# A change to a kernel

A Trainium2 kernel in Tile. Each change is traced through the code before it is run; then its result is given, and at the end why.

## The inputs

From the reference program:

~~~python
D_MODEL = 1024
BATCH = 1
SEQ = 128
DEPTH = 2
DEC_BATCH = 1
DEC_SEQ = 256
PAST_LEN = 128
GRID_W = 64
N_DIR = 2
D_MIX = D_MODEL
GROUP_W = D_MIX // 4
HEAD_DIM = 64
N_HEADS_G = GROUP_W // HEAD_DIM
D_FF = 4 * D_MODEL
MOD_CH = 6
NORM_EPS = 1e-6
LB_FLOOR = 1e-30
RW_LORA_W = 16
RW_LORA_A = 16
RW_LORA_G = 32
RW_GN_EPS = 64e-5
RW_COLS = 3 * GROUP_W + N_DIR * RW_LORA_W + N_DIR * RW_LORA_A + RW_LORA_G
RW_SPLITS = [GROUP_W, 2 * GROUP_W, 3 * GROUP_W, 3 * GROUP_W + N_DIR * RW_LORA_W,
             3 * GROUP_W + N_DIR * RW_LORA_W + N_DIR * RW_LORA_A]
HG_CHUNK = 16
HG_COLS = 5 * GROUP_W
SSD_GROUPS = 2
SSD_STATE = 128
SSD_CHUNK = 64
SS_CONV_CH = GROUP_W + 2 * SSD_GROUPS * SSD_STATE
SS_COLS = GROUP_W + SS_CONV_CH + N_DIR * N_HEADS_G
LRU_C = 8.0
LR_COLS = 2 * GROUP_W
CONV_W = 4
CONV_PAD_L = 2
CONV_PAD_R = 1
P_IN = RW_COLS + HG_COLS + SS_COLS + LR_COLS
kernel_name = 'hybrid_bidir_recurrent_diffusion_step'
_first_inputs = setup_inputs
~~~

The reference program's inputs, by name, type and shape:

~~~text
x_prompt: float32 [1, 128, 1024]
x_sample: float32 [1, 256, 1024]
state_rwkv: float32 [1, 2, 2, 4, 64, 64]
state_hgrn: float32 [1, 2, 2, 4, 64, 64]
state_ssd: float32 [1, 2, 2, 4, 64, 128]
state_lru: float32 [1, 2, 2, 256]
c: float32 [1, 1024]
c_ctx: float32 [1024]
mod_w: float32 [2, 1024, 6144]
mod_b: float32 [2, 6144]
norm_g: float32 [2, 4, 1024]
w_in: float32 [2, 1024, 3688]
w_out: float32 [2, 1024, 1024]
rw_mu: float32 [2, 864]
rw_w0: float32 [2, 2, 256]
rw_w2: float32 [2, 2, 16, 256]
rw_a0: float32 [2, 2, 256]
rw_a2: float32 [2, 2, 16, 256]
rw_g2: float32 [2, 32, 256]
rw_kk: float32 [2, 256]
rw_ka: float32 [2, 256]
rw_rk: float32 [2, 4, 64]
rw_ln_w: float32 [2, 256]
rw_ln_b: float32 [2, 256]
hg_lb: float32 [2, 2, 256]
hg_norm: float32 [2, 256]
ss_conv_w: float32 [2, 4, 768]
ss_conv_b: float32 [2, 768]
ss_dt_bias: float32 [2, 2, 4]
ss_A_log: float32 [2, 2, 4]
ss_D: float32 [2, 4]
ss_norm: float32 [2, 256]
lr_conv_w: float32 [2, 4, 256]
lr_conv_b: float32 [2, 256]
lr_wa: float32 [2, 2, 4, 64, 64]
lr_ba: float32 [2, 2, 256]
lr_wx: float32 [2, 2, 4, 64, 64]
lr_bx: float32 [2, 2, 256]
lr_lam: float32 [2, 2, 256]
mlp_w1: float32 [2, 1024, 4096]
mlp_w2: float32 [2, 4096, 1024]
~~~

## The kernel

This version passes the check below. Parts that the changes do not touch are left out, as marked.

~~~python
import math
from contextlib import ExitStack, contextmanager
import numpy as np
import concourse.bass as bass
import concourse.tile as tile
from concourse import mybir
from concourse._compat import with_exitstack
F32 = mybir.dt.float32
F32R = mybir.dt.float32r
I32 = mybir.dt.int32
AF = mybir.ActivationFunctionType
OP = mybir.AluOpType
AX = mybir.AxisListType
PSUM = bass.MemoryType.PSUM
L = 2
D = 1024
NCTX, NLAT, NT = 128, 256, 384
KT = D // 128
NFF = 32
EPS = 1e-6
GN_EPS = 64e-5
DECAY = math.exp(-0.5)
GELU_C = math.sqrt(2.0 / math.pi)
GAP = 386
NSTASH, HELD, MW = 7, 3, 4
RIGHT = ("hgrn", "ssd", "lru")
WORK = 112 + 60
RATE = {"left": 112, "right": 50, "tail": 1}
PSTEP = 4
FIRST, PEND, MEND = 12, 0.86, 1.0
ORD, RUSH = 9, 102
EARLY, LATE = (((0, 1), (0, 2)), ((1, 1), (1, 2))), (((1, 0),), ())
FRESH = 2
CONV = tuple(range(17, 23)) + (25, 26)
TOK = (0, 130, 258)
LEVELS = (1, 2, 4, 8, 16, 32)
RW0, HG0, SS0, LR0 = 0, 864, 2144, 3176
def _tile_columns():
    r = lambda a, n=128: list(range(a, a + n))
    t = [r(RW0 + 768, 96) + r(SS0 + 1024, 8)]
    t += [r(RW0 + 256), r(RW0 + 384), r(RW0), r(RW0 + 128), r(RW0 + 512), r(RW0 + 640)]
    for p in range(2):
        for part in (2, 3, 0, 1, 4):
            t.append(r(HG0 + part * 256 + p * 128))
    t += [r(SS0 + 256 + 128 * i) for i in range(6)] + [r(SS0 + 128 * i) for i in range(2)]
    t += [r(LR0 + 256 + 128 * i) for i in range(2)] + [r(LR0 + 128 * i) for i in range(2)]
    return t
COLS = _tile_columns()
NTILE = len(COLS)
GROUPS = ("rwkv", "hgrn", "ssd", "lru")
T_HG, T_SS, T_LR = 7, 17, 25
_r = sum((list(range(*{"hgrn": (T_HG, T_SS), "ssd": (T_SS, T_LR), "lru": (T_LR, NTILE)}[k])) for k in RIGHT), [])
ORDER = [0, 1, 3, 5] + _r[:ORD] + [2, 4, 6] + _r[ORD:]
def _constants():
    p = np.arange(128)[:, None]
    j = np.arange(128)[None, :]
    hp, s = p // 64, p % 64
    hj, t = j // 64, j % 64
    same = hp == hj
    c = {}
    c["ident"] = p == j
    c["stack"] = s == np.arange(64)[None, :]
    c["bd"] = same
    c["ones"] = np.ones((128, 128))
    c["le"] = p <= j
    c["ge"] = p >= j
    t = np.arange(64)[None, :]
    c["fm"] = np.concatenate([s < t, s <= t], axis=1)
    c["bm"] = np.concatenate([s > t, s >= t], axis=1)
    up, down = (s % 2 == 0) & (t == s + 1), (s % 2 == 1) & (t == s - 1)
    c["f1"], c["b1"] = -1.0 * np.concatenate([down, up], axis=1), -1.0 * np.concatenate([up, down], axis=1)
    for h in LEVELS:
        block = s // (2 * h) == t // (2 * h)
        if h > 1:
            c[f"wf{h}"] = block & ((s // h) % 2 == 1) & ((t // h) % 2 == 0)
            c[f"wb{h}"] = block & ((s // h) % 2 == 0) & ((t // h) % 2 == 1)
        c[f"a{h}"] = block & (s // h != t // h)
    q = np.arange(128)[:, None]
    c["mix"] = np.concatenate([q < 88, q < 48, q < 8], axis=1)
    return {k: np.asarray(v, np.float32) for k, v in c.items()}
CONST = _constants()
COFF = {}
_o = 0
for _k, _v in CONST.items():
    COFF[_k] = (_o, _v.shape[1])
    _o += _v.shape[1]
NCONST = _o
POFF = {}
_o = 0
for _k, _n in (("mu", 7), ("w0", 4), ("a0", 4), ("kk", 2), ("ka", 2), ("rk", 2), ("lnw", 2), ("lnb", 2),
               ("hgn", 2), ("ssn", 2), ("scw", 24), ("scb", 6), ("lcw", 8), ("lcb", 2), ("g1", 8), ("g2", 8),
               ("ba", 4), ("bx", 4), ("lam", 4), ("lb", 4), ("alog", 8), ("dtb", 8), ("dd", 256)):
    POFF[_k] = (_o, _n)
    _o += _n
NPAR = _o
def layout(i):
    a = {k: np.asarray(v) for k, v in i.items()}
    o = {}
    o["xp"], o["xs"] = a["x_prompt"].reshape(NCTX, D), a["x_sample"].reshape(NLAT, D)
    cc = np.stack([a["c_ctx"].reshape(D), a["c"].reshape(D)])
    cv = np.zeros((128, KT, 32), np.float32)
    cv[:, :, :2] = cc.reshape(2, KT, 128).transpose(2, 1, 0)
    o["cond"] = cv
    o["mod_w"], o["mod_b"], o["norm_g"] = a["mod_w"], a["mod_b"], a["norm_g"]
    w = np.zeros((L, NTILE, 128, KT, 128), np.float32)
    for n, cols in enumerate(COLS):
        w[:, n, :, :, :len(cols)] = a["w_in"][:, :, cols].reshape(L, KT, 128, len(cols)).transpose(0, 2, 1, 3)
    o["win"] = w.reshape(L, NTILE, 128, KT * 128)
    o["wout"] = a["w_out"].reshape(L, KT, 128, D)
    o["w1"] = np.ascontiguousarray(
        a["mlp_w1"].reshape(L, KT, 128, NFF, 128).transpose(0, 3, 2, 1, 4)).reshape(L, NFF, 128, KT * 128)
    o["w2"] = a["mlp_w2"].reshape(L, NFF, 128, D)
    lora = np.zeros((L, 128, 2, 256), np.float32)
# ... lines 114 to 126 left out
    def put(nm, v):
        off, n = POFF[nm]
        par[:, :, off:off + n] = v
# ... lines 130 to 156 left out
OUTS = {"yp": (NCTX, D), "ys": (NLAT, D), "n_rw": (128, L, 2, 2, 64), "n_hg": (128, L, 2, 2, 64),
        "n_ss": (128, L, 2, 256), "n_lr": (128, L, 2, 2)}
def returned(r):
    rw = r["n_rw"].reshape(2, 64, L, 2, 2, 64).transpose(2, 3, 4, 0, 5, 1).reshape(1, L, 2, 4, 64, 64)
    hg = r["n_hg"].reshape(2, 64, L, 2, 2, 64).transpose(2, 3, 4, 0, 1, 5).reshape(1, L, 2, 4, 64, 64)
    ss = r["n_ss"].transpose(1, 2, 3, 0).reshape(1, L, 2, 4, 64, 128)
    lr = r["n_lr"].transpose(1, 2, 3, 0).reshape(1, L, 2, 256)
    return (r["yp"].reshape(1, NCTX, D), r["ys"].reshape(1, NLAT, D),
            *(np.ascontiguousarray(v) for v in (rw, hg, ss, lr)))
def finished(flow):
    try:
        while True:
            next(flow)
    except StopIteration as e:
        return e.value
class Trunk:
    def __init__(self, ctx, tc, a, o):
        self.ctx, self.tc, self.nc, self.a, self.o = ctx, tc, tc.nc, a, o
        nc = tc.nc
        self.T, self.V, self.S, self.G = nc.tensor, nc.vector, nc.scalar, nc.gpsimd
        pool = lambda name, **k: ctx.enter_context(tc.tile_pool(name=name, **k))
        self.keep = pool("keep", bufs=1)
        self.lay = pool("lay", bufs=1)
        self.wts = pool("wts", bufs=2)
        self.hp = pool("hp", bufs=1)
        self.tiny = pool("tiny", bufs=3)
        self.ps = pool("ps", bufs=2, space=PSUM)
        self.n = 0
    def name(self, s):
        self.n += 1
        return f"{s}_{self.n}"
    BANKS = {"pj": 2, "md": 1, "r0": 1, "r1": 1, "r2": 1, "h": 2}
    def bank(self, tag=None):
        tag = tag or self.lane
        return self.ps.tile([128, 512], F32, tag=tag, bufs=self.BANKS[tag], name=self.name(tag))
    def small(self, n, tag, dt=F32, bufs=None):
        k = {} if bufs is None else {"bufs": bufs}
        return self.tiny.tile([128, n], dt, tag=tag, name=self.name(tag), **k)
    def c(self, nm):
        o, n = COFF[nm]
        return self.cst[:, o:o + n]
    def p(self, nm, i=None, n=1):
        o, w = POFF[nm]
        if i is None:
            return self.par[self.l][:, o:o + w]
        return self.par[self.l][:, o + i:o + i + n]
    def rsqrt(self, m, n, tag):
        V = self.V
        b = self.small(n, tag + "b", I32)
        y = self.small(n, tag + "y")
        mh = self.small(n, tag + "m")
        t = self.small(n, tag + "t")
        V.tensor_scalar(b, m.bitcast(I32), 1, None, op0=OP.logical_shift_right)
        V.tensor_scalar(y.bitcast(I32), b, -1.0, float(0x5F3759DF), op0=OP.mult, op1=OP.add)
        V.tensor_scalar(mh, m, -0.5, None, op0=OP.mult)
        for _ in range(3):
            if n == 1:
                V.scalar_tensor_tensor(t, y, mh, y, op0=OP.mult, op1=OP.mult)
            else:
                V.tensor_mul(t, y, y)
                V.tensor_mul(t, t, mh)
            V.scalar_tensor_tensor(y, t, 1.5, y, op0=OP.add, op1=OP.mult)
        return y
    def start(self):
        nc, a = self.nc, self.a
        self.cst = self.keep.tile([128, NCONST], F32, name="cst")
        nc.sync.dma_start(self.c("ident"), a["cst"][:, 0:128])
        self.par = [self.keep.tile([128, NPAR], F32, name=f"par{l}") for l in range(L)]
        self.csil = self.keep.tile([128, KT, 32], F32, name="csil")
        cond = self.lay.tile([128, KT, 32], F32, tag="row", name="cond")
        nc.sync.dma_start(cond, a["cond"])
        self.home = [a["xp"], a["xs"][0:128], a["xs"][128:256]]
        sg = self.lay.tile([128, KT, 32], F32, tag="mb", name="condsg")
        self.S.activation(sg, cond, AF.Sigmoid)
        self.V.tensor_mul(self.csil, cond, sg)
        self.onec = self.c("ones")[:, 0:1]
        h = self.begin()
        self.reset = self.keep.tile([128, NT], F32, name="reset")
        self.G.memset(self.reset, 1.0)
        self.G.memset(self.reset.rearrange("p (c t) -> p c t", t=64)[:, :, 0], 0.0)
        return h
    def begin(self):
        nc, a, V, T = self.nc, self.a, self.V, self.T
        h = self.split_buffers()
        scale, sh = (self.lay.tile([128, KT, 2], F32, tag=t, name=self.name(t)) for t in ("scale", "sh"))
        W, nk = D // 2, KT // 2
        with self.tc.tile_pool(name="first", bufs=1) as pool, self.tc.tile_pool(name=self.name("np"), bufs=2) as self.np:
            ws, mbs, xs = [], [], []
            for f in range(2):
                for k in range(KT):
                    w = pool.tile([128, 2, W], F32, tag=f"w{f}_{k}", name=self.name("w"))
                    src = a["mod_w"][0, k * 128:k * 128 + 128, W * f:]
                    nc.sync.dma_start(w, bass.AP(tensor=src.tensor, offset=src.offset, ap=[[6 * D, 128], [D, 2], [1, W]]))
                    ws.append(w)
                    if f == 0 and k == 0:
                        for l in range(L):
                            nc.sync.dma_start(self.par[l], a["par"][l])
                    if f == 0 and k % 2 and k < 7:
                        t = k // 2
                        x = pool.tile([128, D], F32, tag=f"x{t}", name=self.name("x"))
                        nc.sync.dma_start(x, self.home[t])
                        xs.append(x)
                    if k == 5:
                        mb = self.np.tile([64, W], F32, tag="mb", name=self.name("mb"))
                        src = a["mod_b"][0]
                        nc.sync.dma_start(mb, bass.AP(tensor=src.tensor, offset=src.offset + W * f,
                                                      ap=[[D, 2], [0, 32], [1, W]]))
                        mbs.append(mb)
            banks = {t: [self.bank(b) for b in bs] for t, bs in enumerate((("r0", "r1"), ("r2", "h"), ("h", "md")))}
            self.parameters()
            for t in range(3):
                self.turn_over(xs[t], banks[t])
            for f in range(2):
                ps = self.bank("pj")
                for k in range(KT):
                    for i in range(2):
                        T.matmul(ps[32 * i:32 * i + 32, :W], self.csil[:, k, :], ws[f * KT + k][:, i, :],
                                 start=k == 0, stop=k == KT - 1)
                row = self.np.tile([64, W], F32, tag="row", name=self.name("row"))
                V.tensor_add(row, ps[0:64, :W], mbs[f])
                pt = self.bank("pj")
                for q in range(nk):
                    T.transpose(pt[:, q * 64:q * 64 + 64], row[:, q * 128:q * 128 + 128], self.c("ident")[0:64, 0:64])
                v = pt[:, 0:64 * nk].rearrange("p (q i r) -> p q i r", q=nk, i=2)
                ks = slice(nk * f, nk * f + nk)
                self.S.activation(sh[:, ks, :], v[:, :, 0, 0:2], AF.Copy)
                off = POFF["g1"][0] + nk * f
                V.scalar_tensor_tensor(scale[:, ks, :], v[:, :, 1, 0:2], 1.0,
                                       self.par[0][:, off:off + nk, None].to_broadcast([128, nk, 2]), op0=OP.add, op1=OP.mult)
                for t in range(3):
                    self.modulate(t, ks, banks[t], *h, scale, sh)
        return h
    def state(self, nm, sh):
        t = self.mp.tile([128] + sh, F32, tag=nm, name=self.name(nm))
        self.nc.sync.dma_start(t, self.a[nm][:, self.l])
        return t
    def unit(self, src, pool=None, bufs=2, engine=None):
        raw = self.wts.tile([128, 1024], F32, tag="raw", name=self.name("raw"), bufs=2)
        self.nc.sync.dma_start(raw, src)
        return self.split_tile(pool or self.wts, "w", raw, 1024, bufs, engine)
    def rows_steps(self, w, h, last=None):
        ps = self.bank("pj")
        (whi, wlo), (hhi, hlo) = w, h
        steps = [(w, x, k) for k in range(KT) for w, x in ((whi, hhi), (whi, hlo), (wlo, hhi))]
        cuts = [lambda v: v]
        if last is not None:
            others = slice(0, 3, 2) if last == 1 else slice(0, 2)
            cuts = [lambda v, s=s: v.rearrange("p (t c) -> p t c", t=3)[:, s, :] for s in (others, slice(last, last + 1))]
        for cut in cuts:
            out = cut(ps[:, :NT])
            for i, (w, x, k) in enumerate(steps):
                self.T.matmul(out, w[:, k * 128:k * 128 + 128], cut(x[:, k, :]), start=i == 0, stop=i == 3 * KT - 1)
                if cut is cuts[-1] and i % PSTEP == PSTEP - 1 and i < 3 * KT - 1:
                    yield
        return ps
    def rows_by_tokens(self, w, h, last):
        return finished(self.rows_steps(w, h, last))
    def projection(self, l, n, h):
        early = l and n in ORDER[:FRESH]
        w = self.unit(self.a["win"][l, n], engine=self.G if early else None)
        ps = yield from self.rows_steps(w, h, 2 if early else None)
        t = self.stash.tile([128, GAP + 3], F32, tag="st", name=self.name("st"), bufs=NSTASH)
        if n in CONV:
            for c0, c1 in ((0, 2), (130, 132), (388, 389)):
                self.G.memset(t[:, c0:c1], 0.0)
            self.S.activation(t[:, 2:130], ps[:, :128], AF.Copy)
            self.S.activation(t[:, 132:388], ps[:, 128:NT], AF.Copy)
        else:
            self.S.activation(t[:, :NT], ps[:, :NT], AF.Copy)
        self.made[n] = t
        self.turns.append(n)
        yield
    def tokens_by_cols(self, acc, w, x, t, first, last):
        (whi, wlo), (xh, xl) = w, x
        s = slice(t * 128, t * 128 + 128)
        for a, ww, st, sp in ((xh, whi, first, False), (xh, wlo, False, False), (xl, whi, False, last)):
            for n in range(2):
                self.T.matmul(acc[n], a[:, s], ww[:, n * 512:n * 512 + 512], start=st, stop=sp)
    def accumulate(self, acc, parts, first, held=0, pool=None):
        n = len(parts) - held
        for i, (src, x) in enumerate(parts[:n]):
            w = self.unit(src)
            for t in range(3):
                self.tokens_by_cols(acc[t], w, x, t, first and i == 0, False)
        kept = [(self.unit(src, *((pool, held - 2) if i < held - 2 else ())), x) for i, (src, x) in enumerate(parts[n:])]
        def finish(t):
            for i, (w, x) in enumerate(kept):
                self.tokens_by_cols(acc[t], w, x, t, first and i + n == 0, i == held - 1)
            return acc[t]
        return finish
    def modulation(self, l, g, hold, pool, bank="md"):
        nc, a = self.nc, self.a
        ps = self.bank(bank)
        mb = self.lay.tile([128, 512], F32, tag="mb", name=self.name("mb"))
        src = a["mod_b"][l]
        nc.sync.dma_start(mb, bass.AP(tensor=src.tensor, offset=src.offset + 2048 * g,
                                      ap=[[512, 4], [0, 32], [1, 512]]))
        for k in range(KT):
            w = []
            for j in range(4):
                w.append(pool.tile([128, 512], F32, tag="mw", name=self.name("mw"), bufs=MW))
                c = 2048 * g + 512 * j
                nc.sync.dma_start(w[j], a["mod_w"][l, k * 128:k * 128 + 128, c:c + 512])
            for j in range(4):
                self.T.matmul(ps[32 * j:32 * j + 32, :], self.csil[:, k, :], w[j], start=k == 0, stop=k == KT - 1)
            if k < KT - 1:
                yield
        row = self.lay.tile([128, 512], F32, tag="row", name=self.name("row"))
        self.V.tensor_add(row, ps, mb)
        def put(nm, t, j):
            hold[nm] = self.tc.dram_tile([2, D], F32, name=self.name(nm))
            for jj in range(2):
                nc.sync.dma_start(hold[nm][:, 512 * jj:512 * jj + 512], t[32 * (j + jj):32 * (j + jj) + 2, :])
        def scaled(nm, j, gi, plus):
            gp = self.lay.tile([128, 512], F32, tag="mb", name=self.name("gp"))
            src = a["norm_g"][l, gi]
            r = slice(32 * j, 32 * j + 64)
            nc.sync.dma_start(gp[r, :], bass.AP(tensor=src.tensor, offset=src.offset, ap=[[512, 2], [0, 32], [1, 512]]))
            self.V.scalar_tensor_tensor(gp[r, :], row[r, :], plus, gp[r, :], op0=OP.add, op1=OP.mult)
            put(nm, gp, j)
# ... lines 377 to 386 left out
    def inverse_rms(self, halves):
        acc = self.small(2, "nacc", bufs=6)
        for i, v in enumerate(halves):
            junk = self.np.tile([128, 512], F32, tag="junk", name=self.name("junk"), bufs=1)
            self.S.activation(junk, v, AF.Square, scale=1.0 / 32, accum_out=acc[:, i:i + 1])
        V = self.V
        m, mh, y, t = (self.small(1, n, bufs=6) for n in ("nm", "nh", "ny", "nt"))
        V.tensor_scalar(m, acc[:, 0:1], EPS, None, op0=OP.add)
        self.S.activation(y, acc[:, 1:2], AF.Sqrt, bias=m)
        V.tensor_scalar(mh, acc[:, 1:2], m, -0.5, op0=OP.add, op1=OP.mult)
        V.reciprocal(y, y)
        V.scalar_tensor_tensor(t, y, mh, y, op0=OP.mult, op1=OP.mult)
        V.scalar_tensor_tensor(y, t, 1.5, y, op0=OP.add, op1=OP.mult)
        return y
    def split_buffers(self):
        return tuple(self.hp.tile([128, KT, NT], F32R, tag=t, name=self.name(t)) for t in ("hhi", "hlo"))
    def turn_over(self, x, banks):
        r = self.inverse_rms([x[:, 512 * n:512 * n + 512] for n in range(2)])
        diag = self.np.tile([128, 128], F32, tag="diag", name=self.name("diag"))
        self.V.tensor_scalar(diag, self.c("ident"), r, None, op0=OP.mult)
        for k in range(KT):
            c = slice(k % 4 * 128, k % 4 * 128 + 128)
            self.T.matmul(banks[k // 4][:, c], x[:, k * 128:k * 128 + 128], diag, start=True, stop=True)
    def modulate(self, t, ks, banks, hhi, hlo, scale, sh):
        j = 0 if t == 0 else 1
        s = slice(t * 128, t * 128 + 128)
        h = self.np.tile([128, ks.stop - ks.start, 128], F32, tag="h", name=self.name("h"), bufs=3)
        for k in range(ks.start, ks.stop):
            pt = banks[k // 4][:, k % 4 * 128:k % 4 * 128 + 128]
            self.S.activation(hhi[:, k, s], pt, AF.Identity, bias=sh[:, k, j:j + 1], scale=scale[:, k, j:j + 1])
            self.V.tensor_scalar(h[:, k - ks.start, :], pt, scale[:, k, j:j + 1], sh[:, k, j:j + 1], op0=OP.mult, op1=OP.add)
        self.V.tensor_sub(hlo[:, ks, s], h, hhi[:, ks, s].bitcast(F32))
    def prenorm(self, x, t, pt, hhi, hlo, scale, sh):
        j = 0 if t == 0 else 1
        halves = [x[:, 512 * q:512 * q + 512] for q in range(2)]
        for q in range(2):
            pick = self.c("ident")[0:16, 8 * j + 4 * q:8 * j + 4 * q + 4, None].to_broadcast([16, 4, 128])
            self.T.matmul(pt[q], sh, pick, start=True, stop=False)
        xs = []
        for q in range(2):
            xs.append(self.np.tile([128, 512], F32, tag=f"xs{q}", name=self.name("xs"), bufs=1))
            (self.G if q else self.V).tensor_mul(xs[q], halves[q], scale[:, j, 512 * q:512 * q + 512])
        r = self.inverse_rms(halves)
        diag = self.np.tile([128, 128], F32, tag="diag", name=self.name("diag"))
        self.V.tensor_scalar(diag, self.c("ident"), r, None, op0=OP.mult)
        s = slice(t * 128, t * 128 + 128)
        for q in range(2):
            for i in range(4):
                c = slice(i * 128, i * 128 + 128)
                self.T.matmul(pt[q][:, c], xs[q][:, c], diag, start=False, stop=i == 3)
            k = slice(4 * q, 4 * q + 4)
            v = pt[q].rearrange("p (k t) -> p k t", k=4)
            self.S.activation(hhi[:, k, s], v, AF.Copy)
            self.V.tensor_sub(hlo[:, k, s], v, hhi[:, k, s].bitcast(F32))
    def postnorm(self, x, acc, gate, t):
        j = 0 if t == 0 else 1
        ys = []
        for n in range(2):
            y = self.np.tile([128, 512], F32, tag="pn", name=self.name("pn"), bufs=3)
            self.V.tensor_mul(y, acc[n], gate[:, j, 512 * n:512 * n + 512])
            ys.append(y)
        r = self.inverse_rms(acc)
        for n in range(2):
            v = x[:, 512 * n:512 * n + 512]
            self.V.scalar_tensor_tensor(v, ys[n], r, v, op0=OP.mult, op1=OP.add)
    def acc_banks(self, tags):
        return [[self.bank(b) for b in bs] for bs in tags]
    def split_tile(self, pool, tag, v, n, bufs=1, engine=None):
        hi = pool.tile([128, n], F32R, tag=tag + "h", name=self.name(tag + "h"), bufs=bufs)
        lo = pool.tile([128, n], F32R, tag=tag + "l", name=self.name(tag + "l"), bufs=bufs)
        self.S.activation(hi, v, AF.Copy)
        (engine or self.V).tensor_sub(lo, v, hi.bitcast(F32))
        return hi, lo
    def mlp(self, l, h, fp, held, pool, tags):
        a, acc = self.a, None
        for half in range(2):
            parts = []
            for f in range(NFF // 2):
# ... lines 465 to 467 left out
                r = fp.tile([128, NT], F32, tag="relu", name=self.name("relu"), bufs=2)
                self.S.activation(r, ps[:, :NT], AF.Relu)
                self.V.tensor_mul(r, r, r)
                parts.append((a["w2"][l, n], self.split_tile(fp, f"f{f}", r, NT)))
            acc = acc or self.acc_banks(tags)
            finish = self.accumulate(acc, parts, half == 0, half * held, pool)
        return finish
    @contextmanager
    def residual(self, gate, then, order, side="left", bufs=3):
        nc = self.nc
        rows = lambda v: bass.AP(tensor=v.tensor, offset=v.offset, ap=[[0, 128], [D, 2], [1, D]])
        with self.tc.tile_pool(name=self.name("np"), bufs=2, side=side, reuse_waits="tile") as self.np:
            home, queue, x = self.home, list(order), {}
            def load():
                t = queue.pop(0)
                x[t] = self.np.tile([128, D], F32, tag="x", name=self.name("x"), bufs=bufs)
                nc.sync.dma_start(x[t], home[t])
            for _ in range(bufs):
                load()
            g = self.np.tile([128, 2, D], F32, tag="gate", name=self.name("gate"), bufs=1)
            nc.sync.dma_start(g, rows(gate))
            if then:
                self.home = [self.tc.dram_tile([128, D], F32, name=self.name("xd")) for t in range(3)]
                h = self.split_buffers()
                scale = self.np.tile([128, 2, D], F32, tag="scale", name=self.name("scale"), bufs=1)
                nc.sync.dma_start(scale, rows(then[1]))
                sh = self.np.tile([2 * KT, 128], F32, tag="sh", name=self.name("sh"), bufs=1)
                nc.sync.dma_start(sh, then[0].rearrange("j (k c) -> (j k) c", c=128))
            else:
                self.home, h = [self.o["yp"], self.o["ys"][0:128], self.o["ys"][128:256]], None
            def step(t, acc, tags):
                self.postnorm(x[t], acc, g, t)
                for c in [slice(0, D)] if then else [slice(0, 512), slice(512, D)]:
                    nc.sync.dma_start(self.home[t][:, c], x[t][:, c])
                if then:
                    self.prenorm(x[t], t, [self.bank(b) for b in tags], *h, scale, sh)
                if queue:
                    load()
            yield step, h
    def layer(self, l, h):
        self.l = l
        self.lora = None
        pool = lambda nm, side="left": self.tc.tile_pool(name=f"{nm}{l}", bufs=1, side=side, reuse_waits="tile")
        with pool("mo") as self.mo:
            h = self.mixers(l, h)
        with pool("ff") as fp, pool("kf", "right") as kf:
            tags = ("r0", "r1"), ("r2", "h"), ("h", "md")
            finish = self.mlp(l, h, fp, HELD, kf, tags)
            then = None
            if l + 1 < L:
                self.l, n = l + 1, self.mods[l + 1]
                then = n["sh1"], n["sc1"]
            with self.residual(self.mods[l]["g2"], then, range(3), bufs=2) as (step, h):
                for t in range(3):
                    step(t, finish(t), tags[t])
        return h
    def run(self):
        self.mods = [{} for _ in range(L)]
        h = self.start()
        for l in range(L):
            h = self.layer(l, h)
    def softplus(self, x, n, tag):
        V = self.V
        y, t, q = (self.small(n, tag + k) for k in ("y", "t", "q"))
        V.tensor_scalar(t, x, -1.0, None, op0=OP.mult)
        V.tensor_tensor(t, t, x, op=OP.max)
        self.S.activation(y, t, AF.Exp, scale=-1.0)
        V.tensor_scalar(t, y, 2.0, None, op0=OP.add)
        V.reciprocal(t, t)
# ... lines 537 to 541 left out
        V.scalar_tensor_tensor(q, q, 1.0, y, op0=OP.add, op1=OP.mult)
        V.tensor_scalar(t, x, 0.0, None, op0=OP.max)
        V.scalar_tensor_tensor(q, q, 2.0, t, op0=OP.mult, op1=OP.add)
        return q
    def parameters(self):
        V, S = self.V, self.S
        keep = lambda n, nm: self.keep.tile([128, n], F32, name=nm)
        par = lambda l, nm: self.par[l][:, POFF[nm][0]:POFF[nm][0] + POFF[nm][1]]
        self.spn, self.aneg, self.kab = [], [], []
        for l in range(L):
            x = self.small(4, "px")
            V.tensor_scalar(x, par(l, "lam"), -1.0, None, op0=OP.mult)
            t = keep(4, f"spn{l}")
            V.tensor_scalar(t, self.softplus(x, 4, "sp"), -8.0, None, op0=OP.mult)
            self.spn.append(t)
            t = keep(8, f"aneg{l}")
            S.activation(t, par(l, "alog"), AF.Exp)
            V.tensor_scalar(t, t, -1.0, None, op0=OP.mult)
            self.aneg.append(t)
            t = keep(2, f"kab{l}")
            V.tensor_scalar(t, par(l, "ka"), -1.0, 1.0, op0=OP.mult, op1=OP.add)
            self.kab.append(t)
        mx, tot, cum = self.small(4, "lbm"), self.small(4, "lbt"), self.small(4, "lbc")
        V.tensor_tensor(mx, par(0, "lb"), par(1, "lb"), op=OP.max)
        e = []
        for l in range(L):
            t = self.small(4, "lbe", bufs=L)
            V.tensor_sub(t, par(l, "lb"), mx)
            S.activation(t, t, AF.Exp)
# ... lines 571 to 577 left out
        for l in range(L):
            if l:
                V.tensor_add(cum, cum, e[l])
            f, o = keep(4, f"lbf{l}"), keep(4, f"lbo{l}")
            V.tensor_sub(f, cum, e[0])
            V.tensor_scalar(o, f, -1.0, 1.0, op0=OP.mult, op1=OP.add)
# ... lines 584 to 586 left out
    def mt(self, shape, tag, bufs=1, dt=F32):
        return self.mp.tile(shape, dt, tag=tag, name=self.name(tag), bufs=bufs)
    def conv(self, x, w, b, out):
        self.S.activation(out, x[:, 0:GAP], AF.Identity, bias=b, scale=w[0])
        for j in range(1, 4):
            self.V.scalar_tensor_tensor(out, x[:, j:j + GAP], w[j], out, op0=OP.mult, op1=OP.add)
    def lru(self, l):
        V, S, T = self.V, self.S, self.T
        self.lane = "h"
        lrw = self.mt([128, 1024], "lrw")
        self.nc.sync.dma_start(lrw, self.a["lrw"][l])
        s0 = self.state("s_lr", [2, 2])
        xc = self.mt([128, 2, GAP], "lxc")
        for hf in range(2):
            self.conv((yield from self.need(T_LR + hf)), [self.p("lcw", 2 * j + hf) for j in range(4)], self.p("lcb", hf), xc[:, hf, :])
        yb = out = self.mo.tile([128, 2, NT], F32, tag="o_lr", name=self.name("o_lr"))
        for hf in range(2):
            S.activation(yb[:, hf, :], (yield from self.need(T_LR + 2 + hf))[:, :NT], AF.Copy)
            yield 0.5
        r, i, a = (self.mt([128, 4, GAP], k) for k in ("lr", "li", "la"))
        for g, dst, bias in ((0, r, "ba"), (1, i, "bx")):
            for q in range(4):
                ps = self.bank()
                T.matmul(ps[:, :GAP], lrw[:, (g * 4 + q) * 128:(g * 4 + q + 1) * 128], xc[:, q % 2, :],
                         start=True, stop=True)
                S.activation(dst[:, q, :], ps[:, :GAP], AF.Sigmoid, bias=self.p(bias, q))
                yield 0.7
        t = self.mt([128, 4, GAP], "lt")
        for q in range(4):
            sc = self.spn[l][:, q:q + 1]
            S.activation(t[:, q, :], r[:, q, :], AF.Tanh, scale=sc)
        for q in range(4):
            sc = self.spn[l][:, q:q + 1]
            S.activation(a[:, q, :], r[:, q, :], AF.Exp, scale=sc)
        S.activation(r, a, AF.Square)
        V.scalar_tensor_tensor(t, r, 1.0, t, op0=OP.add, op1=OP.mult)
        V.tensor_scalar(t, t, -1.0, 0.0, op0=OP.mult, op1=OP.max)
        S.activation(t, t, AF.Sqrt)
        for d in range(2):
            V.tensor_mul(i[:, 2 * d:2 * d + 2, :], i[:, 2 * d:2 * d + 2, :], xc)
# ... lines 627 to 629 left out
        for q in range(4):
# ... lines 631 to 638 left out
            V.tensor_copy(nst[:, d, hf:hf + 1], h[:, q, e:e + 1])
        self.nc.sync.dma_start(self.o["n_lr"][:, l], nst)
        y2 = self.mt([128, 4, GAP], "li")[:, 0:2, 0:NT]
        S.activation(y2, yb, AF.Square)
        V.tensor_scalar(y2, y2, 0.044715, 1.0, op0=OP.mult, op1=OP.add)
        V.tensor_mul(y2, y2, yb)
        S.activation(y2, y2, AF.Tanh, scale=GELU_C)
        V.scalar_tensor_tensor(yb, y2, 1.0, yb, op0=OP.add, op1=OP.mult)
        V.tensor_add(h[:, 0:2, :], h[:, 0:2, :], h[:, 2:4, :])
# ... lines 648 to 652 left out
        return out
    def heads(self, out, lhsT, rhs, start=True, stop=True):
        for r in (slice(0, 64), slice(64, 128)):
            self.T.matmul(out[r], lhsT[r], rhs[r], start=start, stop=stop)
    def flips(self, out, z):
        for r in (slice(0, 64), slice(64, 128)):
            self.T.matmul(out[r], z[r], self.c("stack")[r], start=True, stop=True)
    def lora_tile(self):
        if self.lora is None:
            self.lora = self.rwkv_shift(0, (yield from self.need(0)), self.mo.tile([128, NT], F32, tag="lora", name=self.name("lora")))
            self.S.activation(self.lora[0:32, :], self.lora[0:32, :], AF.Tanh)
            self.S.activation(self.lora[64:96, :], self.lora[64:96, :], AF.Sigmoid)
        return self.lora
    def shift_parameters(self):
        V = self.V
        self.omu, self.mua, self.mub = self.small(7, "omu"), self.small(3, "mua"), self.small(3, "mub")
        V.tensor_scalar(self.omu, self.p("mu"), -1.0, 1.0, op0=OP.mult, op1=OP.add)
        for j, n in enumerate((4, 2, 6)):
            V.tensor_mul(self.mua[:, j:j + 1], self.p("mu", n), self.c("mix")[:, j:j + 1])
            V.tensor_sub(self.mub[:, j:j + 1], self.p("mu", n), self.mua[:, j:j + 1])
    def channel_rms(self, vs, sqt):
        T = self.T
# ... lines 675 to 693 left out
    def ssd(self, l):
        V, S, T = self.V, self.S, self.T
# ... lines 696 to 748 left out
        out = self.mo.tile([128, 2, NT], F32, tag="o_ss", name=self.name("o_ss"))
# ... lines 750 to 761 left out
        def state_change(d, i):
            xw = self.mt([128, 4, 64], "sxw")
            V.tensor_mul(xw, xt[i].rearrange("p (h e) -> p h e", h=4),
                         w4[:, d, i, :, None].to_broadcast([128, 4, 64]))
            ps = self.bank()
            for g in range(2):
                T.matmul(ps[:, g * 128:g * 128 + 128], bt[i][:, g * 128:g * 128 + 128],
                         xw[:, 2 * g:2 * g + 2, :], start=True, stop=True)
            return ps
# ... lines 771 to 839 left out
    def hgrn(self, l):
        V, S, T, G = self.V, self.S, self.T, self.G
# ... lines 842 to 846 left out
        W = 2 * (NT + 32)
        def across(z, d, n, o=0):
            return z[:, o:o + 2 * n].rearrange("p (i x) -> p i x", i=2)[:, :, 0:d]
        def sides(z, h, lo=0, hi=NT):
            v = across(z, hi, NT + h)[:, :, lo:hi]
            return v.rearrange("p i (b u t) -> p b i u t", u=2, t=h)[:, :, :, 0, :]
        out = self.mo.tile([128, 2, NT], F32, tag="o_hg", name=self.name("o_hg"))
        os, gs = [out[:, p, :] for p in range(2)], []
        for p in range(2):
            F, K, Q = (self.mt([128, W], n) for n in ("hF", "hK", "hQ"))
# ... lines 857 to 955 left out
    def rwkv_shift(self, n, raw, out):
        V = self.V
        raw = raw[:, :NT]
# ... lines 959 to 965 left out
        def add(kind, m):
            o, i = {"prev": (c(out, 1, 128), c(raw, 0, 127)), "next": (c(out, 0, 127), c(raw, 1, 128)),
                    "left": (g(out, 1, 64), g(raw, 0, 63)), "right": (g(out, 0, 63), g(raw, 1, 64)),
                    "up": (c(out, 192, 384), c(raw, 128, 320)), "down": (c(out, 128, 320), c(raw, 192, 384))}[kind]
            V.scalar_tensor_tensor(o, i, m, o, op0=OP.mult, op1=OP.add)
# ... lines 971 to 976 left out
    def rwkv(self, l):
        V, S, T, G, nc = self.V, self.S, self.T, self.G, self.nc
# ... lines 979 to 985 left out
        def lora(slot, p, t=slice(0, NT)):
            r = slice(32 * (slot // 2), 32 * (slot // 2) + 32)
            c = (slot % 2) * 256 + p * 128
            ps = self.bank()
            ps = ps[:, :t.stop - t.start]
            T.matmul(ps, lw[r, c:c + 128], la[r, t], start=True, stop=True)
            return ps
        out = self.outs["rwkv"] = self.mo.tile([128, 2, NT], F32, tag="o_rw", name=self.name("o_rw"))
# ... lines 994 to 1018 left out
    def rwkv_inputs(self, p):
        V, S, T, G = self.V, self.S, self.T, self.G
        ident = self.c("ident")
# ... lines 1022 to 1032 left out
        ps = self.bank()
# ... lines 1034 to 1040 left out
        ps = self.bank()
# ... lines 1042 to 1045 left out
        ps = self.bank()
        for c in range(6):
            self.flips(ps[:, c * 64:c * 64 + 64], vt[:, c * 64:c * 64 + 64])
        S.activation(vc.rearrange("p u e -> p (u e)"), ps[:, :NT], AF.Copy)
        yield 1.5
        return kt, rt, vt, kk, vc
    def rwkv_bonus(self, p, ready, ks):
        kt, rt, vt, kk, vc = ready
        self.lane = "r0"
        b = self.mt([128, NT], "rb", 3)
        self.V.scalar_tensor_tensor(b, rt, self.p("rk", p), ks, op0=OP.mult, op1=OP.mult)
        ps = self.bank()
        self.T.matmul(ps[:, :NT], self.c("bd"), b, start=True, stop=True)
        self.V.tensor_mul(vt, vt, ps[:, :NT])
        yield 0.5
    def rwkv_output(self, p, lora, bonus, ytok, out, g=None):
        V, S, T = self.V, self.S, self.T
# ... lines 1063 to 1066 left out
        sq = sq.rearrange("p (u e) -> p u e", e=64)
        sm, vr = self.small(n, "rsm"), self.small(n, "rvr")
        V.tensor_reduce(sm, y, axis=AX.X, op=OP.add)
        V.scalar_tensor_tensor(y, sm[:, :, None].to_broadcast([128, n, 64]), -1.0 / 64, y, op0=OP.mult, op1=OP.add)
        S.activation(sq, y, AF.Square)
        V.tensor_reduce(vr, sq, axis=AX.X, op=OP.add)
        V.tensor_scalar(vr, vr, 1.0 / 64, GN_EPS, op0=OP.mult, op1=OP.add)
        r = self.rsqrt(vr, n, "rk")
        V.tensor_mul(y, y, r[:, :, None].to_broadcast([128, n, 64]))
        ps = self.bank()
        for i in range(n):
            self.flips(ps[:, i * 64:i * 64 + 64], y[:, i, :])
        S.activation(out, ps[:, :64 * n], AF.Identity, bias=self.p("lnb", p), scale=self.p("lnw", p))
        V.tensor_add(out, out, bonus)
        V.tensor_mul(out, out, lora(4, p, c))
        self.made[f"p{p}" if g is None else f"o{g}"] = out
        yield 0.3 * n
    def rwkv_vectors(self, l, p, d, lora, ready, ks):
        V, S, G = self.V, self.S, self.G
        kt, rt, vt, kk, vc = ready
        self.lane = "r0"
        b, a, e, ei = (self.mt([128, NT], k, n) for k, n in (("rb", 3), ("ra", 2), ("rE", 2), ("rEi", 2)))
        S.activation(b, lora(d, p), AF.Sigmoid, bias=self.p("w0", 2 * d + p))
        S.activation(a, lora(2 + d, p), AF.Sigmoid, bias=self.p("a0", 2 * d + p))
        seq = b if d == 0 else b[:, ::-1]
        V.tensor_tensor_scan(seq, self.reset, seq, 0.0, op0=OP.mult, op1=OP.add)
        S.activation(e, b, AF.Exp, scale=-DECAY)
        S.activation(ei, b, AF.Exp, scale=DECAY)
        kd = self.mt([128, NT], "rb", 3)
        V.tensor_scalar(kd, a, self.p("ka", p), self.kab[l][:, p:p + 1], op0=OP.mult, op1=OP.add)
# ... lines 1097 to 1103 left out
        return kk, rt, a, kd, e, ei
    def rwkv_direction(self, p, d, vecs, vc, s0, ytok, nst, then=None):
        cur = None
        for g in ((0, 1, 2) if d == 0 else (0, 2, 1)):
            if g == 0:
                cur = None
            elif g == (1 if d == 0 else 2):
                cur = s0
            cur = yield from self.rwkv_group(d, g, vecs, vc[:, 2 * g:2 * g + 2, :], cur,
                                             ytok[:, 2 * g:2 * g + 2, :], nst)
            if then:
                yield from then(g)
    def rwkv_group(self, d, g, vecs, vc, cur, y, nst):
        V, S, T, G = self.V, self.S, self.T, self.G
# ... lines 1118 to 1136 left out
        ps = self.bank()
        for u in range(2):
            for j in range(2):
                T.matmul(ps[:, (2 * u + j) * 128:(2 * u + j + 1) * 128], bk[:, j, u], ar[:, u], start=True, stop=True)
        prod = mt([128, 2, 2, 2, 64], "rP")
        mask = self.c("fb"[d] + "m")
        V.tensor_mul(prod.rearrange("p u j i t -> p (u j) (i t)"), ps.rearrange("p (q m) -> p q m", q=4),
                     mask[:, None, :].to_broadcast([128, 4, 128]))
        yield 1.1
        first = self.c("fb"[d] + "1").rearrange("p (x t) -> p x t", x=2)
        ps = self.bank()
        for u in range(2):
            for h in range(2):
                r = slice(64 * h, 64 * h + 64)
                T.matmul(ps[r, u * 64:u * 64 + 64], ar[r, u, 0, :], bk[r, 0, u, h, :], start=True, stop=True)
        pt = self.bank()
        for j in range(2):
            for u in range(2):
                T.transpose(pt[:, (2 * j + u) * 128:(2 * j + u + 1) * 128], bk[:, j, u].rearrange("p h t -> p (h t)"),
                            self.c("ident"))
        inv = mt([128, 2, 2, 64], "rI")
        V.tensor_mul(inv[:, 1], prod[:, :, 0, 0, :], first[:, 1, None, :].to_broadcast([128, 2, 64]))
        V.tensor_mul(inv[:, 0], ps[:, :128].rearrange("p (u s) -> p u s", u=2),
                     first[:, 0, None, :].to_broadcast([128, 2, 64]))
        tok = bk.rearrange("p j u h t -> p (j u) (h t)")
        S.activation(tok, pt.rearrange("p (q k) -> p q k", q=4), AF.Copy)
        yield 1
        flat = inv.rearrange("p x u s -> p (x u) s")
        V.tensor_add(flat, flat, stack[:, None, :].to_broadcast([128, 4, 64]))
        for h in LEVELS[1:]:
            ps = self.bank()
# ... lines 1168 to 1170 left out
            V.tensor_mul(w, ps[:, :128].rearrange("p (u s) -> p u s", u=2),
                         self.c(f"w{'fb'[d]}{h}")[:, None, :].to_broadcast([128, 2, 64]))
            for u in range(2):
                o = 256 + u * 64
# ... lines 1175 to 1183 left out
        for n, c in enumerate((0, 1) if d == 0 else (1, 0)):
            prev[c] = cur
            ps = self.bank()
            o = ps[:, 0:64]
            self.heads(o, prod[:, c, 1, 0, :], vc[:, c, :], True, cur is None)
            if cur is not None:
                self.heads(o, ar[:, c, 0, :], cur, False, True)
            w = mt([128, 64], "rw")
            S.activation(w, o, AF.Copy)
            self.heads(ps[:, 64:128], inv[:, 1, c, :], w)
            u = mt([128, 64], f"ru{c}")
            S.activation(u, ps[:, 64:128], AF.Copy, scale=-1.0)
            us[c] = u
            if g == (2 if d == 0 else 1) and n == 1:
                break
            o = ps[:, 128:192]
            T.matmul(o, tok[:, 2 + c, :], vc[:, c, :], start=True, stop=False)
            T.matmul(o, tok[:, c, :], u, start=False, stop=True)
            new = nst if g == 0 and n == 1 else self.mt([128, 64], "rS", 6)
            z = 63 if d == 0 else 0
# ... lines 1204 to 1209 left out
            cur = new
            yield 0.8
        ps = self.bank()
        for c in range(2):
            o = ps[:, c * 64:c * 64 + 64]
            self.heads(o, prod[:, c, 1, 1, :], vc[:, c, :], True, False)
            if prev[c] is not None:
                self.heads(o, ar[:, c, 1, :], prev[c], False, False)
            self.heads(o, prod[:, c, 0, 1, :], us[c], False, True)
        v = ps[:, :128].rearrange("p (u e) -> p u e", u=2)
        if d == 0:
            S.activation(y, v, AF.Copy)
        else:
            V.tensor_add(y, y, v)
        yield 0.9
        return cur
    def projections(self, l, h):
        order = list(ORDER)
        while order:
            while len(self.turns) >= NSTASH and self.turns[-NSTASH] not in self.taken:
                yield False
            n = order.pop(0)
            if l == 0 and n == ORDER[2]:
                self.nc.sync.dma_start(self.cst[:, 128:], self.a["cst"][:, 128:])
            for _ in self.projection(l, n, h):
                yield True
    def modulations(self, l, pool):
        for k, g in EARLY[l]:
            for _ in self.modulation(k, g, self.mods[k], pool):
                yield True
    def need(self, n):
        while n not in self.made:
            yield n, 0
        self.taken.add(n)
        return self.made[n]
    def mixers(self, l, h):
        self.outs, self.made, self.turns, self.taken = {}, {}, [], set()
        pool = lambda nm, side: self.tc.tile_pool(name=f"{nm}{l}", bufs=1, side=side, reuse_waits="tile")
        def lane(side, names):
            for nm in names:
                with pool(nm, side) as self.mp:
                    self.outs[nm] = yield from getattr(self, nm)(l)
        rwkv = ExitStack()
        def left():
            self.mp = rwkv.enter_context(pool("rwkv", "left"))
            yield from self.rwkv(l)
        with pool("mod", "left") as mods, pool("st", "left") as self.stash, rwkv:
            self.mw = mods
            steps = {"left": left(), "right": lane("right", RIGHT)}
# ... lines 1259 to 1261 left out
            def supply(part):
                for f, first, n, end in (("proj", FIRST * 24 // PSTEP, NTILE * 24 // PSTEP, PEND),
                                         ("mods", 0, 8 * len(EARLY[l]), MEND)):
                    while self.traced[f] < first + (n - first) * min(part / end, 1.0) and next(self.flow[f], False):
                        self.traced[f] += 1
# ... lines 1267 to 1289 left out
                if not steps and not seat.get("tail"):
                    for f in self.flow.values():
                        for _ in f:
                            pass
                    steps["tail"] = self.tail(l)
        return self.normed
    def tail(self, l):
        a, m = self.a, self.mods[l]
        tags, tiles = (("pj", "pj"), ("h", "h"), ("md", "r2")), (0, 2, 1)
        acc = self.acc_banks(tags)
        def split(v, n):
            hi, lo = (self.stash.tile([128, GAP + 3], F32, tag="st", name=self.name("o"), bufs=NSTASH)[:, :n].bitcast(F32R)
                      for _ in range(2))
            self.S.activation(hi, v, AF.Copy)
            self.V.tensor_sub(lo, v, hi.bitcast(F32))
            return hi, lo
        for i, k in enumerate([2 * GROUPS.index(k) + j for k in RIGHT for j in range(2)] + [0]):
            if k == 0:
                yield from self.need("p0")
            w = self.unit(a["wout"][l, k])
            x = split(self.outs[GROUPS[k // 2]][:, k % 2, :], NT)
            for t in tiles:
                self.tokens_by_cols(acc[t], w, x, t, i == 0, False)
                yield 1.3
        w = self.unit(a["wout"][l, 1])
        with self.residual(m["g1"], (m["sh2"], m["sc2"]), tiles, "right", 2) as (step, self.normed):
            for t in tiles:
                v = yield from self.need(f"o{t}")
                x = split(v, 128)
                self.tokens_by_cols(acc[t], w, x, 0, False, True)
                yield 1.3
                step(t, acc[t], tags[t])
                yield 3
            for k, g in LATE[l]:
                for _ in self.modulation(k, g, self.mods[k], self.mw, "r0"):
                    pass
@with_exitstack
def trunk_kernel(ctx, tc, a, o):
    Trunk(ctx, tc, a, o).run()
def build(shapes):
    import concourse.bacc as bacc
    nc = bacc.Bacc("TRN2", target_bir_lowering=False, num_devices=1)
    a = {k: nc.dram_tensor(f"in_{k}_dram", s, F32, kind="ExternalInput").ap() for k, s in shapes.items()}
    o = {k: nc.dram_tensor(f"out_{k}_dram", s, F32, kind="ExternalOutput").ap() for k, s in OUTS.items()}
    with tile.TileContext(nc) as tc:
        trunk_kernel(tc, a, o)
    return nc
def kernel(**inputs):
    from concourse.bass_utils import run_bass_kernel_spmd
    arrays = layout(inputs)
    nc = build({k: v.shape for k, v in arrays.items()})
    r = run_bass_kernel_spmd(nc, [{f"in_{k}_dram": v for k, v in arrays.items()}], core_ids=[0])
    return returned({k: r.results[0][f"out_{k}_dram"] for k in OUTS})
~~~

## The check

Each version is built for the chip and then run in the instruction-level simulator with its race detector on. The run must end, and the outputs must be finite and agree with the reference within bounds. A version can fail by a data race, a semaphore race, a deadlock, NaN or inf, wrong values, a read of memory that it has not written, or a refusal by the build. The simulator fills memory that was never written with NaN and refuses most reads of bytes that still belong to an earlier tile. Tile gives a tile its slot at its first write; tiles of one tag take their slots in the order in which the code first writes them, while other ready work may be reordered; a deadlock over slots is found when the kernel is built.

## Change 1, to the kernel above

~~~diff
--- before.py
+++ after.py
@@ -1331,7 +1331,7 @@
     nc = bacc.Bacc("TRN2", target_bir_lowering=False, num_devices=1)
     a = {k: nc.dram_tensor(f"in_{k}_dram", s, F32, kind="ExternalInput").ap() for k, s in shapes.items()}
     o = {k: nc.dram_tensor(f"out_{k}_dram", s, F32, kind="ExternalOutput").ap() for k, s in OUTS.items()}
-    with tile.TileContext(nc) as tc:
+    with tile.TileContext(nc, linearize=True) as tc:
         trunk_kernel(tc, a, o)
     return nc
 def kernel(**inputs):
~~~

### Trace

1. The diff has one hunk, in `build`: `tile.TileContext(nc)` becomes `tile.TileContext(nc, linearize=True)`. It touches no buffer, bank, tag, shape or index. It changes only how the traced instructions are ordered, and with that the slot grants and semaphores that Tile generates.

2. What does the flag do? The Trainium skill does not say. The name reads as "issue in traced order, without priority reordering". Data dependencies come from the traced accesses, and these are unchanged. The kernel has no `then_inc` or `wait_ge` of its own in the printed lines. The question is whether traced order is a feasible schedule: every first write of a tile must find a slot whose previous tile has all its readers traced earlier.

3. PSUM in `begin`. `banks` takes r0, r1, r2, h, h, md, which is 1+1+1+2+1 = 6 tiles, matching `BANKS`. They are first written in `turn_over` and read in `modulate` for f=0 (banks index 0) and f=1 (index 1). The tag "pj" has 2 slots. For f=0, `ps` and `pt` take both. For f=1, `ps` needs the first slot, whose reader `V.tensor_add(row, ps[0:64, :W], mbs[f])` is already traced. The second `pt` follows the `sh` and `scale` reads of the first. `mb` has two tiles on `bufs=2`. `cond` and `sg` are last read in `tensor_mul(self.csil, cond, sg)`, long before tags "row" and "mb" of `lay` are used again. No write here outruns its release.

4. Weights in `accumulate`, tag "w" with 2 slots. In half 1, `held` = 3 and n = 16 − 3 = 13. Parts 0 to 12 are consumed by `tokens_by_cols` directly after `unit`. `kept` has i=0 with `i < held - 2`, so it goes to `pool` (kf) with bufs 1, and i=1, 2 take the two `wts` slots, whose earlier readers (parts 11, 12) are traced. They stay live until `finish(2)`. Does another `unit` come in between? The printed loop `step(t, finish(t), tags[t])` calls none, so the two slots suffice.

5. Bank reuse after the MLP, tags ("r0","r1"), ("r2","h"), ("h","md"). At t=0 `prenorm` takes r0 and r1 after `postnorm` has read `acc[0]`. At t=1 it takes r2 and one h slot; acc[1]'s h tile has been read by then and acc[2] holds the other. At t=2 it needs h and md: acc[2] has been read, and the t=1 tile was read by `S.activation(hhi...)` and `tensor_sub(hlo...)`. `acc` is created after half 0's projections and lives across half 1's, which use "pj" through `rows_steps` if lines 465 to 467 call it; those lines are left out.

6. `residual` with `bufs=2`. Two `load()` calls fill both x slots. The third sits at the end of `step`, after the store DMA and `prenorm` have read x[t], so its slot is free in traced order. `split_buffers` tiles hhi and hlo have one slot each. The new pair is first written in `prenorm`, after the old pair's last printed readers (all projections flushed before `steps["tail"]`, and the MLP's first matmuls).

7. The stash, 7 slots of tag "st". `projections` yields False while `self.turns[-NSTASH] not in self.taken`, so tile 8 of ORDER is traced only after `need` has handed out tile 1. The guard marks the handout, not the last read. In `lru`, `conv` reads the tile with no yield after `need` returns, and the `S.activation(yb...)` copy does likewise; `lora_tile` passes it straight to `rwkv_shift`. Whether hgrn, ssd and rwkv_inputs yield between `need` and the last read lies in left-out lines. Such a yield would let a stash write be traced ahead of the read that frees its slot, which a free scheduler tolerates and a fixed order cannot. The guard's design points to trace order being kept feasible.

8. `tail`. `split` takes two "st" tiles per trip and reads them in the next three `tokens_by_cols`. `acc` holds pj, pj, h, h, md, r2; rwkv's printed lanes use "r0", and the lane of `rwkv_group` is in left-out lines. The `unit` weights cycle through two slots, each consumed before the next but one. In `modulation`, `MW` = 4 covers the four `w[j]` of one k, all read before the next k's loads.

9. Late constants. `dma_start(self.cst[:, 128:], ...)` is traced at ORDER[2] of layer 0, after 2 projections of 6 yields each; `FIRST * 24 // PSTEP` = 72 steps are the first target, of which the stash guard lets 7 projections, 42 steps, through. A reader traced before it would read memory not yet written under any order, so the flag adds no exposure.

10. Weighing. Arithmetic, accumulation order per bank and operands are unchanged, so wrong values, NaN and races have no new source in the printed code. The remaining risk is a slot deadlock under fixed order. The riskiest access is the stash write in `projection`, closed by the `self.turns[-NSTASH] not in self.taken` guard together with the immediate reads that are printed. Every printed slot cycle traced above is feasible in program order. The forecast is a pass, with a deadlock found at build as the next most likely outcome.

Verdict before the run: it passes the check (chance of passing: 70 in 100).

### Result

The version deadlocked.

~~~text
DeadlockException: Deadlock detected!
Tile r2_217_1103 (needed by I-1104, InstMatmult from kernel.py::1155) is waiting for a slot of tag 'r2' of pool 'ps' (bufs=1); all of that tag's slots are held by r2_216_1098.
If the tiles on a line above must be live at the same time, raise bufs= for their tag or give some of them another tag.
  line 1340, in kernel: nc = build({k: v.shape for k, v in arrays.items()})
  line 1334, in build: with tile.TileContext(nc, linearize=True) as tc:
~~~

## Trying a fix

The message says that `r2_217_1103`, wanted by the matmult of line 1155, waits for the only slot of tag `r2`, held by `r2_216_1098`. Counting lines, 1155 is `T.transpose(pt[...` in `rwkv_group`. The two consecutive names fit `ps = self.bank()`, written by the `T.matmul` into `ps[r, ...]`, and `pt = self.bank()`. The last reader of `ps`, the multiply into `inv[:, 0]`, is traced after the transposes. `linearize=True` fixes that order, so `pt` waits for a read that stands behind it. Step 10 called every printed cycle feasible and missed this one. A repair must trace that read before the first transpose. Moving it keeps one bank; PSUM's eight banks are all allotted in `BANKS`, so a second slot is not available. No other printed place shows the same slip.

~~~diff
--- before.py
+++ after.py
@@ -1150,4 +1150,8 @@
                 r = slice(64 * h, 64 * h + 64)
                 T.matmul(ps[r, u * 64:u * 64 + 64], ar[r, u, 0, :], bk[r, 0, u, h, :], start=True, stop=True)
+        inv = mt([128, 2, 2, 64], "rI")
+        V.tensor_mul(inv[:, 1], prod[:, :, 0, 0, :], first[:, 1, None, :].to_broadcast([128, 2, 64]))
+        V.tensor_mul(inv[:, 0], ps[:, :128].rearrange("p (u s) -> p u s", u=2),
+                     first[:, 0, None, :].to_broadcast([128, 2, 64]))
         pt = self.bank()
         for j in range(2):
@@ -1155,8 +1159,4 @@
                 T.transpose(pt[:, (2 * j + u) * 128:(2 * j + u + 1) * 128], bk[:, j, u].rearrange("p h t -> p (h t)"),
                             self.c("ident"))
-        inv = mt([128, 2, 2, 64], "rI")
-        V.tensor_mul(inv[:, 1], prod[:, :, 0, 0, :], first[:, 1, None, :].to_broadcast([128, 2, 64]))
-        V.tensor_mul(inv[:, 0], ps[:, :128].rearrange("p (u s) -> p u s", u=2),
-                     first[:, 0, None, :].to_broadcast([128, 2, 64]))
         tok = bk.rearrange("p j u h t -> p (j u) (h t)")
         S.activation(tok, pt.rearrange("p (q k) -> p q k", q=4), AF.Copy)
~~~

The read of `ps` into `inv[:, 0]` now precedes the first write of `pt`, so the one slot is free in traced order. The moved multiplies read `prod`, `ps` and `first`, not `bk`, and the in-place copy into `tok` still follows the transposes. No tile or byte is added. The build stopped early, so a second cycle of this kind in left-out lines of `hgrn`, `ssd` or `rwkv_inputs` may be hidden; that is the main doubt. Chance of passing: 66 in 100.

The patched version passed the check.

The pass confirms that the order was the fault and that no second slot cycle stood behind it; the patched version was not run on a chip. The patch cures the fault for the check and keeps `linearize=True`. It also traces the `inv[:, 1]` multiply before the transposes, which the cycle did not need. The try's "must" is too strong: the message also offers another tag, which was not tried. Step 10 claimed less than the try says: "Every printed slot cycle traced above".

## Why change 1 failed

A tile gets its slot at its first write, and a one-slot tag frees only after the holder's readers finish. The check's statement gives the first half. The message shows the slot still held by the earlier tile, and the passing patch, which moves the last read of that tile, bears out the second half. Before the change the scheduler could place the read of `ps` ahead of the transposes, because ready work may be reordered. The patched version writes that order into the code and no longer depends on reordering here.

On a chip. The build stops while the instructions are being ordered, so no program exists and nothing reaches a chip.

The trace in hindsight. No step visited the banks of `rwkv_group`. Step 8 touched it only with "the lane of `rwkv_group` is in left-out lines" and moved on. Step 10 then weighed only the cycles already traced and named the stash as the riskiest place, so the untraced `self.bank()` pairs went into the forecast unchecked.

The name of the lane was not needed: no printed line changes `self.lane` between `ps = self.bank()` and `pt = self.bank()`, so both take one tag. In `BANKS` "r0", "r1", "r2" and "md" have one slot, which is enough to make the pair suspect. Step 2 asked the right question and did not apply it here. The counts in steps 3, 4 and 9 (6 banks, 13 parts, a target of 72 steps) hold.

To carry over. When a change fixes Tile's instruction order to the traced order, walk the allocations of every tag and check, for a tag with N slots, that a slot is free in traced order at each first write: where slots are reused in turn, the last use of the tile N allocations earlier must be traced before it. With `bufs=1` that is the previous tile.
